# A change to a kernel

A Trainium2 kernel in Tile. Each change is traced through the code before it is run; then its result is given, and at the end why.

## The inputs

From the reference program:

~~~python
D_MODEL = 1024
BATCH = 1
SEQ = 1024
DEPTH = 1
CHUNK = 64
SGU_BLOCK = 128
SGU_WIDTH = D_MODEL
SGU_GROUPS = 8
SGU_GROUP_DIM = SGU_WIDTH // SGU_GROUPS
RWKV_HEAD = 64
RWKV_WIDTH = D_MODEL
RWKV_HEADS = RWKV_WIDTH // RWKV_HEAD
DECAY_LORA = max(32, int(round(1.8 * D_MODEL ** 0.5 / 32)) * 32)
ICLR_LORA = max(32, int(round(1.8 * D_MODEL ** 0.5 / 32)) * 32)
GATE_LORA = max(32, int(round(0.6 * D_MODEL ** 0.8 / 32)) * 32)
D_FF = int(round(8 * D_MODEL / 3 / 128)) * 128
CONV_WIDTH = 3
LN_EPS = 1e-5
GN_EPS = 64e-5
ALPHA = (2.0 * DEPTH) ** 0.25
BETA = (8.0 * DEPTH) ** -0.25
SHIFT_W = 3 * RWKV_WIDTH + DECAY_LORA + ICLR_LORA + GATE_LORA
IN_COLS = 2 * SGU_WIDTH + SHIFT_W + 2 * D_MODEL
IN_SPLITS = [SGU_WIDTH, 2 * SGU_WIDTH, 2 * SGU_WIDTH + SHIFT_W]
RWKV_SPLITS = [RWKV_WIDTH, 2 * RWKV_WIDTH, 3 * RWKV_WIDTH, 3 * RWKV_WIDTH + DECAY_LORA,
               3 * RWKV_WIDTH + DECAY_LORA + ICLR_LORA]
_first_inputs = setup_inputs
~~~

The reference program's inputs, by name, type and shape:

~~~text
x: float32 [1, 1024, 1024]
ln_in_g: float32 [1024]
ln_in_b: float32 [1024]
w_in: float32 [1, 1024, 7456]
b_gate: float32 [1, 2048]
mu_shift: float32 [1, 3360]
sgu_ln_g: float32 [1, 1024]
sgu_ln_b: float32 [1, 1024]
w_s: float32 [1, 8, 128, 128]
b_s: float32 [1, 8, 128]
w0: float32 [1, 1024]
w2: float32 [1, 64, 1024]
a0: float32 [1, 1024]
a2: float32 [1, 64, 1024]
g2: float32 [1, 160, 1024]
k_k: float32 [1, 1024]
k_a: float32 [1, 1024]
r_k: float32 [1, 16, 64]
lnx_g: float32 [1, 1024]
lnx_b: float32 [1, 1024]
w_o: float32 [1, 1024, 1024]
ln1_g: float32 [1, 1024]
ln1_b: float32 [1, 1024]
w_up: float32 [1, 1024, 5376]
conv_w: float32 [1, 3, 2688]
conv_b: float32 [1, 2688]
w_down: float32 [1, 2688, 1024]
ln2_g: float32 [1, 1024]
ln2_b: float32 [1, 1024]
~~~

## The kernel

This version passes the check below. Parts that the changes do not touch are left out, as marked.

~~~python
from contextlib import ExitStack
import numpy as np
import concourse.bass as bass
from concourse import mybir
from concourse._compat import with_exitstack
from concourse.masks import make_identity
F32 = mybir.dt.float32
F32R = mybir.dt.float32r
AF = mybir.ActivationFunctionType
ALU = mybir.AluOpType
AX = mybir.AxisListType
P = 128
D = 1024
S = 1024
HT = 512
KT = 8
NCH = 8
NPAIR = 8
FF = 2688
NF = FF // P
GRP = 3
ALPHA = 2.0 ** 0.25
LN_EPS = 1e-5
GN_EPS = 64e-5
DECAY_C = float(np.exp(-0.5))
C_W0, C_A0, C_KK, C_KA, C_RK, C_LG, C_LB = (8 * i for i in range(7))
C_BGA, C_BGB, C_MUR, C_MUK, C_MUV = (56 + 8 * i for i in range(5))
C_MUL = 96
C_LNG, C_LNB, C_L1G, C_L1B = 99, 107, 115, 123
C_SLG, C_SLB = 131, 139
C_CW = 147
C_CB = C_CW + 3 * NF
NPAR = C_CB + NF
T_U, T_V, T_R, T_K, T_VAL, T_L, T_GA, T_GB = 0, 8, 16, 24, 32, 40, 43, 51
@with_exitstack
def hybrid_block(ctx: ExitStack, tc, x, w_in, pars, rows, bs, ws, lor, w_o, w_up, w_dn, out):
    nc = tc.nc
    V, A, G, T = nc.vector, nc.scalar, nc.gpsimd, nc.tensor
    const = ctx.enter_context(tc.tile_pool(name="const", bufs=1))
    dram = ctx.enter_context(tc.tile_pool(name="dram", bufs=1, space=bass.MemoryType.DRAM))
    tiny = ctx.enter_context(tc.tile_pool(name="tiny", bufs=4))
    xl_d = dram.tile([KT, P, D], F32, name="xl_d")
    v_d = dram.tile([KT, P, KT, P], F32, name="v_d")
    m_d = dram.tile([KT, P, S], F32, name="m_d")
    a_d = [dram.tile([64, 1040], F32, name=f"a_d{i}") for i in range(2)]
    y_d = [dram.tile([64, 1040], F32, name=f"y_d{i}") for i in range(2)]
    x_d = [dram.tile([64, 1040], F32, name=f"x_d{i}") for i in range(2)]
    ident = const.tile([P, P], F32, name="ident")
    make_identity(nc, ident)
    par = const.tile([P, NPAR], F32, name="par")
    nc.sync.dma_start(par, pars)
    omu = const.tile([P, 27], F32, name="omu")
    V.tensor_scalar(omu, par[:, C_MUR:C_MUR + 27], -1.0, 1.0, ALU.mult, ALU.add)
    oka = const.tile([P, 8], F32, name="oka")
    V.tensor_scalar(oka, par[:, C_KA:C_KA + 8], -0.5, 1.0, ALU.mult, ALU.add)
    hpar = const.tile([P, 40], F32, name="hpar")
    for i, b in enumerate((C_W0, C_A0, C_KA, C_BGA, C_BGB)):
        V.tensor_scalar(hpar[:, 8 * i:8 * i + 8], par[:, b:b + 8], 0.5, None, ALU.mult)
    eps_ln = const.tile([P, 1], F32, name="eps_ln")
    G.memset(eps_ln, LN_EPS)
    eps_gn = const.tile([P, 1], F32, name="eps_gn")
    G.memset(eps_gn, GN_EPS)
    tri = const.tile([P, P], F32, name="tri")
# ... lines 64 to 66 left out
    bones = const.tile([P, P], F32R, name="bones")
    V.tensor_copy(bones, tri)
    cm = const.tile([P, P], F32, name="cm")
    V.scalar_tensor_tensor(cm, tri, -1.0 / 64.0, ident, ALU.mult, ALU.add)
    ones = const.tile([P, P], F32, name="ones")
# ... lines 72 to 74 left out
        rs = slice(64 * q, 64 * q + 64)
        G.affine_select(out=tri[rs, 0:64], in_=tri[rs, 0:64], pattern=[[1, 64]], compare_op=ALU.is_gt,
                        fill=0.0, base=0, channel_multiplier=-1)
        G.affine_select(out=tri[rs, 64:128], in_=tri[rs, 64:128], pattern=[[1, 64]], compare_op=ALU.is_ge,
                        fill=0.0, base=0, channel_multiplier=-1)
    bmsk = const.tile([P, 64], F32, name="bmsk")
    G.memset(bmsk, 1.0)
    for q in range(2):
        rs = slice(64 * q, 64 * q + 64)
        G.affine_select(out=bmsk[rs].rearrange("p (b i) -> p b i", i=16), in_=bmsk[rs].rearrange("p (b i) -> p b i", i=16),
                        pattern=[[-16, 4], [0, 16]], compare_op=ALU.is_ge, fill=0.0, base=-16, channel_multiplier=1)
    smask = const.tile([P, P], F32, name="smask")
    G.memset(smask, 1.0)
    G.memset(smask.rearrange("p (c t) -> p c t", t=64)[:, :, 0:1], 0.0)
    def rstd_of(var, eps, scale=1.0, n=1, tag="rs"):
        s = tiny.tile([P, n], F32, name="rs_s", tag=tag + "s")
        A.activation(s, var, AF.Sqrt, bias=eps, scale=scale)
        r = tiny.tile([P, n], F32, name="rs_r", tag=tag + "r")
        V.reciprocal(r, s)
        return r
    def normalize(dst, src):
        st = tiny.tile([P, 2, 6], F32, name="ln_st")
        for q in range(2):
            V.bn_stats(st[:, q, :], src[:, q * HT:(q + 1) * HT])
        mv = tiny.tile([P, 2], F32, name="ln_mv")
        V.bn_aggr(mv, st)
        r = rstd_of(mv[:, 1:2], eps_ln)
        V.tensor_scalar(dst, src, mv[:, 0:1], r, ALU.subtract, ALU.mult)
    def layer_norm(dst, src, g_bc, b_bc):
        normalize(dst, src)
        V.tensor_tensor(dst, dst, g_bc, ALU.mult)
        G.tensor_tensor(dst, dst, b_bc, ALU.add)
    def split(hi, lo, raw, hi_eng="a", lo_eng="g"):
        if hi_eng == "a":
            A.copy(hi, raw)
        else:
            V.tensor_copy(hi, raw)
        (G if lo_eng == "g" else V).tensor_tensor(lo, raw, hi.bitcast(F32), ALU.subtract)
    def mm3(ps, lh, ll, rh, rl, first, last):
        T.matmul(ps, lh, rh, start=first, stop=False)
        T.matmul(ps, lh, rl, start=False, stop=False)
        T.matmul(ps, ll, rh, start=False, stop=last)
    def pool(name, bufs, space=None, side=None):
        kw = {} if space is None else {"space": space}
        return tc.tile_pool(name=name, bufs=bufs, side=side, reuse_waits="tile", **kw)
    PSUM = bass.MemoryType.PSUM
    st_w, st_s, st_t, st_m, st_l = (ExitStack() for _ in range(5))
    tpool = st_t.enter_context(pool("tpool", 1, side="right"))
    xh = [tpool.tile([P, KT, HT], F32R, name=f"xh{h}") for h in range(2)]
    xlo = [tpool.tile([P, KT, HT], F32R, name=f"xlo{h}") for h in range(2)]
    wp = st_w.enter_context(pool("wp", 2))
    sp = st_s.enter_context(pool("sp", 2))
    ps_m = st_m.enter_context(pool("ps_m", 2, PSUM))
    def load_w(t):
        wr = wp.tile([P, D], F32, name="wr", bufs=1)
        nc.sync.dma_start(wr, w_in[t])
        wh = wp.tile([P, D], F32R, name="wh")
        wl = wp.tile([P, D], F32R, name="wl")
        split(wh, wl, wr)
        return wh, wl
    def gemm(w, h, m=P):
        ps = ps_m.tile([P, HT], F32, name="ps")
        for k in range(KT):
            mm3(ps[0:m, :], w[0][:, k * P:k * P + m], w[1][:, k * P:k * P + m],
                xh[h][:, k, :], xlo[h][:, k, :], k == 0, k == KT - 1)
        return ps
    def shifted(pl, dst, ps, prev, mu, om, m=P):
        sh = pl.tile([P, HT + 1], F32, name="sh")
        if prev is None:
            G.memset(sh[0:m, 0:1], 0.0)
        else:
            G.tensor_copy(sh[0:m, 0:1], prev[0:m, :])
        A.mul(sh[0:m, 1:HT + 1], ps[0:m, :], mu[0:m])
        V.scalar_tensor_tensor(dst, ps[0:m, :], om[0:m], sh[0:m, 0:HT], ALU.mult, ALU.add)
        if prev is not None:
            return None
        cr = tiny.tile([P, 1], F32, name="shc")
        G.tensor_copy(cr[0:m, :], sh[0:m, HT:HT + 1])
        return cr
    lo_p = st_l.enter_context(pool("lora", 1))
    wst_w = lo_p.tile([P, S], F32R, name="wst_w")
    wst_a = lo_p.tile([P, S], F32R, name="wst_a")
    gd0 = lo_p.tile([P, S], F32, name="gd0")
    gd1 = lo_p.tile([96, S], F32R, name="gd1")
    wl_, prevs = [], [None] * 3
    def lora(i, h, ps):
        m = (P, P, 32)[i]
        hs = slice(h * HT, (h + 1) * HT)
        sl = gd0[:, hs] if i == 1 else aw.tile([m, HT], F32, name="gd")
# ... lines 164 to 171 left out
        lo = aw.tile([m, HT], F32, name="gdl")
        for rs, dst in parts:
            V.tensor_copy(dst[rs, hs], sl[rs])
            V.tensor_tensor(lo[rs], sl[rs], dst[rs, hs].bitcast(F32), ALU.subtract)
        mv_ = aw.tile([P, HT], F32, name="gdm")
# ... lines 177 to 186 left out
    with ExitStack() as st:
        aw = st.enter_context(pool("aw", 3))
        ps_t = st.enter_context(pool("ps_ta", 4, PSUM))
        def ln_norm(n):
            xt = aw.tile([P, D], F32, name="xt", bufs=6)
            nc.sync.dma_start(xt, x[n * P:(n + 1) * P, :])
            st_ = tiny.tile([P, 2, 6], F32, name="ln_st")
            for q in range(2):
                V.bn_stats(st_[:, q, :], xt[:, q * HT:(q + 1) * HT])
            mv = tiny.tile([P, 2], F32, name="ln_mv")
            V.bn_aggr(mv, st_)
            r = rstd_of(mv[:, 1:2], eps_ln)
            V.scalar_tensor_tensor(mv[:, 0:1], mv[:, 0:1], -1.0, r, ALU.mult, ALU.mult)
            A.activation(xt, xt, AF.Identity, bias=mv[:, 0:1], scale=r)
            nc.sync.dma_start(xl_d[n], xt)
            return xt
        def ln_spread(n, xt):
            h, off = n // 4, (n % 4) * P
            for q in range(2):
                pt = ps_t.tile([P, 4, P], F32, name="pt")
                xf = aw.tile([P, 4, P], F32, name="xf")
                for k in range(4):
                    kk = 4 * q + k
                    T.transpose(pt[:, k, :], xt[:, kk * P:(kk + 1) * P], ident)
                for k in range(4):
                    gk = par[:, C_LNG + 4 * q + k:C_LNG + 4 * q + k + 1]
                    bk_ = par[:, C_LNB + 4 * q + k:C_LNB + 4 * q + k + 1]
                    if q:
                        A.activation(xf[:, k, :], pt[:, k, :], AF.Identity, bias=bk_, scale=gk)
                    else:
                        V.tensor_scalar(xf[:, k, :], pt[:, k, :], gk, bk_, ALU.mult, ALU.add)
                dh = xh[h][:, 4 * q:4 * q + 4, off:off + P]
                V.tensor_copy(dh, xf)
                (G if q else V).tensor_tensor(xlo[h][:, 4 * q:4 * q + 4, off:off + P], xf, dh.bitcast(F32), ALU.subtract)
        SK = 2
# ... lines 222 to 234 left out
        zrow = aw.tile([64, 1040], F32, name="zrow", bufs=1)
# ... lines 236 to 239 left out
    with ExitStack() as st:
        ep = st.enter_context
# ... lines 242 to 244 left out
        sm = ep(pool("sm", 2))
        ps_p = ep(pool("ps_p", 3, PSUM))
        ps_c = ep(pool("ps_c", 2, PSUM))
        ps_y = ep(pool("ps_y", 1, PSUM))
        def ftile(tag="f", dt=F32):
            return fp.tile([P, HT], dt, name=tag, tag=tag, bufs={"f": 5, "ff": 2}[tag])
        def stile():
            return sp.tile([P, HT], F32, name="fs")
        vst = sp.tile([P, HT], F32, name="fv")[:, 0:6 * KT * KT].rearrange("p (n c s) -> p n c s", n=KT, c=KT)
        vmv = const.tile([P, KT, 2], F32, name="vmv")
        vrs = const.tile([P, KT], F32, name="vrs")
        gen = {}
        HD = (slice(0, 64), slice(64, 128))
        def c8(t):
            return t.rearrange("p (c t) -> p c t", t=64)
        def stage_g(p, nm):
            base, mc = {"k": (T_K, 1), "r": (T_R, 0), "v": (T_VAL, 2)}[nm]
            w = load_w(base + p)
            prev = None
            for h in range(2):
                ps = gemm(w, h)
                dst = b2p.tile([P, HT], F32, name="t_" + nm)
                prev = shifted(b1, dst, ps, prev, par[:, C_MUR + 8 * mc + p:C_MUR + 8 * mc + p + 1],
                               omu[:, 8 * mc + p:8 * mc + p + 1])
                gen[nm, p, h] = dst
            if nm == "v":
                raw = b1.tile([P, 3, P], F32, name="lraw")
                nc.sync.dma_start(raw, lor[p][:, 0:3, :])
                g0w = b2p.tile([P, P], F32, name="g0w")
                nc.sync.dma_start(g0w, lor[p][:, 3, :])
                wah = b1.tile([P, 2, P], F32R, name="wah")
                wal = b1.tile([P, P], F32R, name="wal")
                g1w = b2p.tile([96, P], F32R, name="g1w")
                V.tensor_copy(wah, raw[:, 0:2, :])
                for i in range(2):
                    V.tensor_tensor(wal[HD[i]], raw[HD[i], i, :], wah[HD[i], i, :].bitcast(F32), ALU.subtract)
                V.tensor_copy(g1w, raw[0:96, 2, :])
                V.tensor_tensor(g1w[64:96], raw[64:96, 2, :], g1w[64:96].bitcast(F32), ALU.subtract)
                gen["lw", p] = wah, wal, g0w, g1w
        def head_sum(ps, t):
            th, tl = ftile(dt=F32R), ftile(dt=F32R)
            A.copy(th, t)
            G.tensor_tensor(tl, t, th.bitcast(F32), ALU.subtract)
            T.matmul(ps, bones, th, start=True, stop=False)
            T.matmul(ps, bones, tl, start=False, stop=True)
        def stage_a(p, h):
# ... lines 291 to 296 left out
            pk = ps_p.tile([P, HT], F32, name="pp")
# ... lines 298 to 303 left out
            psw = ps_p.tile([P, HT], F32, name="pp")
            psa = ps_p.tile([P, HT], F32, name="pp")
# ... lines 306 to 316 left out
            gam = b2p.tile([P, NCH, 65], F32, name="gam")
# ... lines 318 to 321 left out
            ar = [b2p.tile([P, NCH, 2, 64], F32, name=f"ar{hd}") for hd in range(2)]
            bk = b1.tile([P, NCH, 2, 64], F32, name="bk")
# ... lines 324 to 335 left out
            nb = b2p.tile([P, NCH, 2, 64], F32, name="nb")
            for hd in range(2):
                rs = HD[hd]
                ot = HD[1 - hd]
                for q in range(2):
                    pg = ps_p.tile([P, 4, 2, 64], F32, name="pp")
# ... lines 342 to 352 left out
            bkt = b2p.tile([P, NCH, P], F32, name="bkt")
            for q in range(2):
                pb = ps_p.tile([P, 4, P], F32, name="pp")
# ... lines 356 to 358 left out
            sv = [b2p.tile([P, NCH, 64], F32, name=f"sv{hd}") for hd in range(2)]
            pv = ps_p.tile([P, NCH, 64], F32, name="pp")
# ... lines 361 to 369 left out
            psb = ps_p.tile([P, HT], F32, name="pp")
            head_sum(psb, bo)
            bv = b2p.tile([P, HT], F32, name="bv")
            V.tensor_tensor(bv, psb, v, ALU.mult)
            gen["u", p, h] = (ar, bkt, sv, nb, gam, bv)
        def stage_b(p, h):
            nb = gen["u", p, h][3]
            i = h
            da = b1.tile([64, 16, 16], F32, name="da")
            nc.sync.dma_start(da, a_d[i][:, 0:1024].rearrange("u (s t) -> u s t", t=64)[:, :, 0:16])
            yd = b1.tile([64, 16, 16], F32, name="yd")
            E = V
            E.tensor_copy(yd, da)
            E.memset(yd.rearrange("u s t -> u (s t)")[:, 0:256:17], 1.0)
            for s in range(1, 15):
                n = 15 - s
                tm = b1.tile([64, 64], F32, name="tm", bufs=2)
# ... lines 387 to 390 left out
            xd = b1.tile([64, 16, 16], F32, name="xd")
            E.tensor_copy(xd, yd.rearrange("u s t -> u t s"))
            y1 = b1.tile([P, NCH, 64], F32, name="iy")
            x1 = b1.tile([P, NCH, 64], F32, name="ix")
# ... lines 395 to 399 left out
            def prod(lhs, rhs):
                pr = ps_p.tile([P, NCH, 64], F32, name="pp")
                for c in range(NCH):
                    for rs in HD:
                        T.matmul(pr[rs, c, :], lhs[rs, c], rhs[rs, c], start=True, stop=True)
                return pr
            rw = b1.tile([P, NCH, 64], F32, name="ir")
            V.tensor_tensor(rw, prod(nb[:, :, 0, :], x1), bmsk.unsqueeze(1).to_broadcast([P, NCH, 64]), ALU.mult)
            y = y1
            for k in range(3):
                yn = (b2p if k == 2 else b1).tile([P, NCH, 64], F32, name="y3" if k == 2 else "ix")
                V.tensor_tensor(yn, prod(rw, y), y1, ALU.add)
                y = yn
            y3 = y
            gen["y3", p, h] = y3
        carry = {}
        def stage_chain(p, h):
            ar, bkt, sv, nb, gam, bv = gen["u", p, h]
            y3 = gen["y3", p, h]
            for hd in range(2):
                rs = HD[hd]
                if h == 0:
                    G.memset(sv[hd][rs, 0, :], 0.0)
                else:
                    G.tensor_copy(sv[hd][rs, 0, :], carry[p][rs, :])
            py = ps_y.tile([P, NCH, 64], F32, name="py")
            for c in range(NCH):
                lastc = h == 1 and c == NCH - 1
                px = ps_c.tile([P, 64], F32, name="pc")
                for hd in range(2):
                    T.matmul(px[HD[hd], :], ar[hd][:, c, 0, :], sv[hd][:, c, :], start=True, stop=True)
                xs = sm.tile([P, 64], F32, name="xs")
                V.tensor_copy(xs, px)
                for hd in range(2):
                    T.matmul(py[HD[hd], c, :], ar[hd][:, c, 1, :], sv[hd][:, c, :], start=True, stop=False)
                if not lastc:
                    sgm = sm.tile([P, 64], F32, name="sgm")
                    for hd in range(2):
                        rs = HD[hd]
                        G.tensor_scalar(sgm[rs, :], sv[hd][rs, c, :], gam[rs, c, 64:65], None, ALU.mult)
                pu = ps_c.tile([P, 64], F32, name="pc")
                for rs in HD:
                    T.matmul(pu[rs, :], y3[rs, c, :], xs[rs, :], start=True, stop=True)
                V.tensor_copy(sv[0][HD[0], c, :], pu[HD[0], :])
                V.tensor_copy(sv[1][HD[1], c, :], pu[HD[1], :])
                if not lastc:
                    pst = ps_c.tile([P, 64], F32, name="pc")
                    for hd in range(2):
                        T.matmul(pst[HD[hd], :], bkt[:, c, HD[hd]], sv[hd][:, c, :], start=True, stop=True)
                    if c == NCH - 1:
                        cr = sm.tile([P, 64], F32, name="cr", bufs=1)
                        carry[p] = cr
                        V.scalar_tensor_tensor(cr, pst, gam[:, c, 64:65], sgm, ALU.mult, ALU.add)
                    else:
                        for hd in range(2):
                            rs = HD[hd]
                            V.scalar_tensor_tensor(sv[hd][rs, c + 1, :], pst[rs, :], gam[rs, c, 64:65], sgm[rs, :],
                                                   ALU.mult, ALU.add)
                for hd in range(2):
                    rs = HD[hd]
                    T.matmul(py[rs, c, :], nb[rs, c, 1, :], sv[hd][rs, c, :], start=False, stop=True)
            yq = ftile("ff")
            A.activation(yq, py.rearrange("p c t -> p (c t)"), AF.Square)
            ssq = tiny.tile([P, NCH], F32, name="ssq")
            V.tensor_reduce(ssq, c8(yq), AX.X, ALU.add)
            rg = rstd_of(ssq, eps_gn, scale=1.0 / 64.0, n=NCH, tag="gn")
            yn = ftile("ff")
            V.tensor_tensor(c8(yn), py, rg.unsqueeze(2).to_broadcast([P, NCH, 64]), ALU.mult)
            gen["yn", p, h] = c8(yn)
        def stage_fin(p, h):
            yn, (_, _, g0w, g1w), bv = gen["yn", p, h], gen["lw", p], gen["u", p, h][5]
            pc = lambda base: par[:, base + p:base + p + 1]
            hs = slice(h * HT, (h + 1) * HT)
            pt = ps_p.tile([P, HT], F32, name="pp")
            for c in range(NCH):
                for rs in HD:
                    T.matmul(pt[rs, c * 64:c * 64 + 64], yn[rs, c, :], ident[rs, rs], start=True, stop=True)
            yf = ftile("ff")
            A.activation(yf, pt, AF.Identity, bias=pc(C_LB), scale=pc(C_LG))
            G.tensor_tensor(yf, yf, bv, ALU.add)
            psg = ps_p.tile([P, HT], F32, name="pp")
            T.matmul(psg, g0w, gd0[:, hs], start=True, stop=False)
            T.matmul(psg, g1w, gd1[:, hs], start=False, stop=True)
            yb = sp.tile([P, HT], F32, name="yb")
            V.tensor_tensor(yb, yf, psg, ALU.mult)
            gen["yb", p, h] = yb
        def stage_v(c):
            w = load_w(T_V + c)
            ps = [gemm(w, h) for h in range(2)]
            for h in range(2):
                tg = stile()
                A.activation(tg, ps[h], AF.Gelu)
                pt = ps_m.tile([P, 4, P], F32, name="ps")
# ... lines 493 to 499 left out
        def stage_vstat():
            for n in range(KT):
                V.bn_aggr(vmv[:, n, :], vst[:, n, :, :])
            A.activation(vrs, vmv[:, :, 1], AF.Sqrt, bias=eps_ln)
            V.reciprocal(vrs, vrs)
        def stage_u(p):
            wu = load_w(T_U + p)
            wst = sp.tile([P, P], F32, name="wst", bufs=1)
            nc.scalar.dma_start(wst, ws[p])
            bsb = sp.tile([P, P], F32, name="bsb", bufs=1)
            nc.scalar.dma_start(bsb, bs[p:p + 1, :].partition_broadcast(P))
            gus = []
            for h in range(2):
                pu = gemm(wu, h)
                gu = sp.tile([P, HT], F32, name="gu")
                A.activation(gu, pu, AF.Gelu)
                gus.append(gu)
            vts = []
            for h in range(2):
                vt = sp.tile([P, HT], F32, name="fv").rearrange("p (n c) -> p n c", c=P)
                nc.scalar.dma_start(vt, v_d[p][:, 4 * h:4 * h + 4, :])
                for n in range(4):
                    m = 4 * h + n
                    V.tensor_scalar(vt[:, n, :], vt[:, n, :], vmv[:, m, 0:1], vrs[:, m:m + 1], ALU.subtract, ALU.mult)
                vts.append(vt)
            gen["sgu", p] = gus, vts, wst, bsb
        def stage_z(p):
            gus, vts, wst, bsb = gen["sgu", p]
            pw = ps_m.tile([P, P], F32, name="ps")
            T.transpose(pw, wst, ident)
            wsT = sp.tile([P, P], F32, name="wst", bufs=1)
            A.copy(wsT[0:64, :], pw[0:64, :])
            A.copy(wsT[64:128, 64:128], pw[64:128, 64:128])
            G.memset(wsT[64:128, 0:64], 0.0)
            pr = ps_m.tile([P, P], F32, name="ps")
            T.matmul(pr, ones, wsT, start=True, stop=True)
            V.scalar_tensor_tensor(bsb, pr, par[:, C_SLB + p:C_SLB + p + 1], bsb, ALU.mult, ALU.add)
            for h in range(2):
                pz = ps_m.tile([P, 4, P], F32, name="ps")
                for n in range(4):
                    T.matmul(pz[:, n, :], vts[h][:, n, :], wsT, start=True, stop=True)
                z = stile()
                V.scalar_tensor_tensor(z.rearrange("p (n c) -> p n c", c=P), pz, par[:, C_SLG + p:C_SLG + p + 1],
                                       bsb.unsqueeze(1).to_broadcast([P, 4, P]), ALU.mult, ALU.add)
                G.tensor_tensor(gus[h], gus[h], z, ALU.mult)
        def stage_ga(p):
            gus = gen["sgu", p][0]
            wg = load_w(T_GA + p)
            for h in range(2):
                pg = gemm(wg, h)
                ga = stile()
                A.activation(ga, pg, AF.Tanh, bias=hpar[:, 24 + p:25 + p], scale=0.5)
                V.scalar_tensor_tensor(gus[h], ga, 1.0, gus[h], ALU.add, ALU.mult)
        def stage_gb(p):
            gus = gen["sgu", p][0]
            wb = load_w(T_GB + p)
            for h in range(2):
                pb = gemm(wb, h)
                gb = stile()
                A.activation(gb, pb, AF.Tanh, bias=hpar[:, 32 + p:33 + p], scale=0.5)
                V.scalar_tensor_tensor(gb, gb, 1.0, gen["yb", p, h], ALU.add, ALU.mult)
                V.tensor_tensor(gus[h], gus[h], gb, ALU.add)
                if p + 1 < NPAIR:
                    nc.scalar.dma_start(m_d[p][:, h * HT:(h + 1) * HT], gus[h])
            return gus
        NU = 2 * NPAIR
        for nm in "krv":
# ... lines 567 to 574 left out
        for u in range(NU):
# ... lines 576 to 592 left out
            else:
                stage_gb(p - 1)
            stage_fin(p, h)
            if h == 1 and p + 2 < NPAIR:
                stage_g(p + 2, "k")
                stage_g(p + 2, "r")
        stage_u(NPAIR - 1)
        stage_z(NPAIR - 1)
        stage_ga(NPAIR - 1)
        gus = stage_gb(NPAIR - 1)
    st_l.close()
    st_t.close()
    xp = ctx.enter_context(pool("xp", 1, side="right"))
    x1h = [xp.tile([P, KT, HT], F32R, name=f"x1h{h}") for h in range(2)]
    x1l = [xp.tile([P, KT, HT], F32R, name=f"x1l{h}") for h in range(2)]
    acc = [xp.tile([P, D], F32, name=f"acc{n}") for n in range(KT)]
    with ExitStack() as st:
        wop = st.enter_context(pool("wop", 1))
        ps_o = st.enter_context(pool("ps_o", 3, PSUM))
        ps_t = st.enter_context(pool("ps_to", 3, PSUM))
        woh = [wop.tile([P, D], F32R, name=f"woh{k}") for k in range(KT)]
        wol = [wop.tile([P, D], F32R, name=f"wol{k}") for k in range(KT)]
        for k in range(KT):
            wr = wop.tile([P, D], F32, name="wor", bufs=2)
            nc.sync.dma_start(wr, w_o[k * P:(k + 1) * P, :])
            split(woh[k], wol[k], wr, lo_eng="v" if k % 2 else "g")
        bx = [wop.tile([P, D], F32, name=f"bx{i}") for i in range(2)]
        for i in range(2):
            nc.scalar.dma_start(bx[i], rows[i:i + 1, :].partition_broadcast(P))
            A.mul(bx[i], bx[i], ALPHA)
        C7 = (KT - 1) * P
        for n in range(KT):
            h, off = n // 4, (n % 4) * P
            mr = wp.tile([P, KT, P], F32, name="wr", bufs=1)
            nc.sync.dma_start(mr[:, 0:KT - 1, :], m_d[0:KT - 1, :, n * P:(n + 1) * P].rearrange("k p t -> p k t"))
            mh = wp.tile([P, D], F32R, name="wh")
            ml = wp.tile([P, D], F32R, name="wl")
            split(mh[:, 0:C7], ml[:, 0:C7], mr.rearrange("p k t -> p (k t)")[:, 0:C7], lo_eng="v")
            split(mh[:, C7:D], ml[:, C7:D], gus[h][:, off:off + P], hi_eng="v", lo_eng="v")
            nc.scalar.dma_start(acc[n], xl_d[n])
            G.tensor_tensor(acc[n], acc[n], bx[0], ALU.mult)
            G.tensor_tensor(acc[n], acc[n], bx[1], ALU.add)
            for j in range(2):
                js = slice(j * HT, (j + 1) * HT)
                po = ps_o.tile([P, HT], F32, name="po")
                for k in range(KT):
                    ks = slice(k * P, (k + 1) * P)
                    mm3(po, mh[:, ks], ml[:, ks], woh[k][:, js], wol[k][:, js], k == 0, k == KT - 1)
                V.scalar_tensor_tensor(acc[n][:, js], po, 0.5, acc[n][:, js], ALU.mult, ALU.add)
            normalize(acc[n], acc[n])
            for q in range(2):
                pt = ps_t.tile([P, 4, P], F32, name="pt2")
                xf = wop.tile([P, 4, P], F32, name="xf2", bufs=2)
                for k in range(4):
                    kk = 4 * q + k
                    T.transpose(pt[:, k, :], acc[n][:, kk * P:(kk + 1) * P], ident)
                for k in range(4):
                    kk = 4 * q + k
                    A.activation(xf[:, k, :], pt[:, k, :], AF.Identity, bias=par[:, C_L1B + kk:C_L1B + kk + 1],
                                 scale=par[:, C_L1G + kk:C_L1G + kk + 1])
                dh = x1h[h][:, 4 * q:4 * q + 4, off:off + P]
                V.tensor_copy(dh, xf)
                V.tensor_tensor(x1l[h][:, 4 * q:4 * q + 4, off:off + P], xf, dh.bitcast(F32), ALU.subtract)
    st_m.close()
    st_s.close()
    st_w.close()
    with ExitStack() as st:
        ep = st.enter_context
        fw = ep(pool("fw", 2))
        fs = ep(pool("fs", 2))
        hp = ep(pool("hp", GRP + 1))
        ps_u = ep(pool("ps_u", 4, PSUM))
        ps_d = ep(pool("ps_d", 4, PSUM))
        def load2(src, nm, bufs):
            wr = fw.tile([P, D], F32, name="wr2")
            nc.sync.dma_start(wr, src)
            wh = fw.tile([P, D], F32R, name=nm + "h", bufs=bufs)
            wl = fw.tile([P, D], F32R, name=nm + "l", bufs=bufs)
            split(wh, wl, wr)
            return wh, wl
        def up(w, h):
            ps = ps_u.tile([P, HT], F32, name="pu")
            for k in range(KT):
                mm3(ps, w[0][:, k * P:(k + 1) * P], w[1][:, k * P:(k + 1) * P],
                    x1h[h][:, k, :], x1l[h][:, k, :], k == 0, k == KT - 1)
            return ps
        bc = [fs.tile([P, D], F32, name=f"bf{i}", bufs=1) for i in range(4)]
        for g in range(NF // GRP):
            hh, hl, wd = [], [], []
            for f in range(g * GRP, (g + 1) * GRP):
                wg = load2(w_up[f], "fu", 3)
                wv = load2(w_up[NF + f], "fu", 3)
                wd.append(load2(w_dn[f * P:(f + 1) * P, :], "fd", GRP))
                th = hp.tile([P, S], F32R, name="th")
                tl = hp.tile([P, S], F32R, name="tl")
                gb = fs.tile([P, S + 2], F32, name="gb", bufs=1)
                G.memset(gb[:, 0:2], 0.0)
                cw = lambda i: par[:, C_CW + i * NF + f:C_CW + i * NF + f + 1]
                ts = []
                for h in range(2):
                    pg = up(wg, h)
                    A.copy(gb[:, 2 + h * HT:2 + (h + 1) * HT], pg)
                    t0 = fs.tile([P, HT], F32, name="t0", bufs=3)
                    A.activation(t0, pg, AF.Identity, bias=par[:, C_CB + f:C_CB + f + 1], scale=cw(2))
                    V.scalar_tensor_tensor(t0, gb[:, 1 + h * HT:1 + (h + 1) * HT], cw(1), t0, ALU.mult, ALU.add)
                    V.scalar_tensor_tensor(t0, gb[:, h * HT:(h + 1) * HT], cw(0), t0, ALU.mult, ALU.add)
                    A.activation(t0, t0, AF.Gelu)
                    ts.append(t0)
                for h in range(2):
                    hs = slice(h * HT, (h + 1) * HT)
                    pv = up(wv, h)
                    V.tensor_tensor(ts[h], ts[h], pv, ALU.mult)
                    V.tensor_copy(th[:, hs], ts[h])
                    G.tensor_tensor(tl[:, hs], ts[h], th[:, hs].bitcast(F32), ALU.subtract)
                hh.append(th)
                hl.append(tl)
            if g == 0:
                for i in range(4):
                    nc.scalar.dma_start(bc[i], rows[2 + i:3 + i, :].partition_broadcast(P))
                for i in range(2):
                    A.mul(bc[i], bc[i], ALPHA)
                for n in range(KT):
                    V.tensor_tensor(acc[n], acc[n], bc[0], ALU.mult)
                    (V if n % 2 else G).tensor_tensor(acc[n], acc[n], bc[1], ALU.add)
            for n in range(KT):
                ns = slice(n * P, (n + 1) * P)
                for j in range(2):
                    js = slice(j * HT, (j + 1) * HT)
                    po = ps_d.tile([P, HT], F32, name="pd")
                    for i in range(GRP):
                        mm3(po, hh[i][:, ns], hl[i][:, ns], wd[i][0][:, js], wd[i][1][:, js], i == 0, i == GRP - 1)
                    V.tensor_tensor(acc[n][:, js], acc[n][:, js], po, ALU.add)
                if g == NF // GRP - 1:
                    layer_norm(acc[n], acc[n], bc[2], bc[3])
                    nc.sync.dma_start(out[n * P:(n + 1) * P, :], acc[n])
def _col_tiles(w):
    k, c = w.shape
    n = (c + P - 1) // P
    if n * P != c:
        w = np.concatenate([w, np.zeros((k, n * P - c), w.dtype)], 1)
    return np.ascontiguousarray(w.reshape(k // P, P, n, P).transpose(2, 1, 0, 3).reshape(n, P, (k // P) * P))
def _cols(v):
    v = np.asarray(v).reshape(-1)
    n = (v.size + P - 1) // P
    v = np.concatenate([v, np.zeros(n * P - v.size, v.dtype)])
    return v.reshape(n, P).T
def _layout(inp):
    g = {k: np.asarray(v) for k, v in inp.items()}
    w_in = g["w_in"][0]
# ... lines 742 to 749 left out
    rows = [g["ln_in_g"], g["ln_in_b"], g["ln1_g"][0], g["ln1_b"][0],
            g["ln2_g"][0], g["ln2_b"][0]]
    c = np.ascontiguousarray
    w2, a2, g2 = g["w2"][0], g["a2"][0], g["g2"][0]
    lor = np.stack([np.tile(w2, (2, 1)), np.tile(a2, (2, 1)), np.tile(g2[P:160], (4, 1)), g2[0:P]])
# ... lines 755 to 763 left out
        _col_tiles(c(g["w_up"][0])),
        c(g["w_down"][0]),
    ]
def kernel(**inputs):
# ... lines 768 to 772 left out
    for i, a in enumerate(_layout(inputs)):
        arrays[f"in_{i}_dram"] = a
        args.append(nc.dram_tensor(f"in_{i}_dram", a.shape, mybir.dt.from_np(a.dtype), kind="ExternalInput").ap())
    args.append(nc.dram_tensor("out_0_dram", (S, D), F32, kind="ExternalOutput").ap())
# ... lines 777 to 781 left out
~~~

## The check

Each version is built for the chip and then run in the instruction-level simulator with its race detector on. The run must end, and the outputs must be finite and agree with the reference within bounds. A version can fail by a data race, a semaphore race, a deadlock, NaN or inf, wrong values, a read of memory that it has not written, or a refusal by the build. The simulator fills memory that was never written with NaN and refuses most reads of bytes that still belong to an earlier tile. Tile gives a tile its slot at its first write; tiles of one tag take their slots in the order in which the code first writes them, while other ready work may be reordered; a deadlock over slots is found when the kernel is built.

## Change 1, to the kernel above

~~~diff
--- before.py
+++ after.py
@@ -22,6 +22,8 @@
 ALPHA = 2.0 ** 0.25
 LN_EPS = 1e-5
 GN_EPS = 64e-5
+NOSYNC = mybir.DependencyInfo(mybir.DependencyClass.NoSync, mybir.DependencyReason.DATA)
+SYNC = mybir.DependencyInfo(mybir.DependencyClass.Sync, mybir.DependencyReason.DATA)
 DECAY_C = float(np.exp(-0.5))
 C_W0, C_A0, C_KK, C_KA, C_RK, C_LG, C_LB = (8 * i for i in range(7))
 C_BGA, C_BGB, C_MUR, C_MUK, C_MUV = (56 + 8 * i for i in range(5))
@@ -92,18 +94,20 @@
         r = tiny.tile([P, n], F32, name="rs_r", tag=tag + "r")
         V.reciprocal(r, s)
         return r
-    def normalize(dst, src):
+    def ln_stats(src):
         st = tiny.tile([P, 2, 6], F32, name="ln_st")
         for q in range(2):
             V.bn_stats(st[:, q, :], src[:, q * HT:(q + 1) * HT])
         mv = tiny.tile([P, 2], F32, name="ln_mv")
         V.bn_aggr(mv, st)
-        r = rstd_of(mv[:, 1:2], eps_ln)
+        return mv, rstd_of(mv[:, 1:2], eps_ln)
+    def ln_scale(src):
+        mv, r = ln_stats(src)
+        V.scalar_tensor_tensor(mv[:, 0:1], mv[:, 0:1], -1.0, r, ALU.mult, ALU.mult)
+        return r, mv[:, 0:1]
+    def normalize(dst, src):
+        mv, r = ln_stats(src)
         V.tensor_scalar(dst, src, mv[:, 0:1], r, ALU.subtract, ALU.mult)
-    def layer_norm(dst, src, g_bc, b_bc):
-        normalize(dst, src)
-        V.tensor_tensor(dst, dst, g_bc, ALU.mult)
-        G.tensor_tensor(dst, dst, b_bc, ALU.add)
     def split(hi, lo, raw, hi_eng="a", lo_eng="g"):
         if hi_eng == "a":
             A.copy(hi, raw)
@@ -125,18 +129,20 @@
     wp = st_w.enter_context(pool("wp", 2))
     sp = st_s.enter_context(pool("sp", 2))
     ps_m = st_m.enter_context(pool("ps_m", 2, PSUM))
-    def load_w(t):
+    def load_w(t, src=None):
         wr = wp.tile([P, D], F32, name="wr", bufs=1)
-        nc.sync.dma_start(wr, w_in[t])
+        nc.sync.dma_start(wr, w_in[t] if src is None else src)
         wh = wp.tile([P, D], F32R, name="wh")
         wl = wp.tile([P, D], F32R, name="wl")
         split(wh, wl, wr)
         return wh, wl
-    def gemm(w, h, m=P):
-        ps = ps_m.tile([P, HT], F32, name="ps")
+    def gemm(w, h, m=P, xs=None, ps=None):
+        if ps is None:
+            ps = ps_m.tile([P, HT], F32, name="ps")
+        th, tl = (xh, xlo) if xs is None else xs
         for k in range(KT):
             mm3(ps[0:m, :], w[0][:, k * P:k * P + m], w[1][:, k * P:k * P + m],
-                xh[h][:, k, :], xlo[h][:, k, :], k == 0, k == KT - 1)
+                th[h][:, k, :], tl[h][:, k, :], k == 0, k == KT - 1)
         return ps
     def shifted(pl, dst, ps, prev, mu, om, m=P):
         sh = pl.tile([P, HT + 1], F32, name="sh")
@@ -190,14 +196,8 @@
         def ln_norm(n):
             xt = aw.tile([P, D], F32, name="xt", bufs=6)
             nc.sync.dma_start(xt, x[n * P:(n + 1) * P, :])
-            st_ = tiny.tile([P, 2, 6], F32, name="ln_st")
-            for q in range(2):
-                V.bn_stats(st_[:, q, :], xt[:, q * HT:(q + 1) * HT])
-            mv = tiny.tile([P, 2], F32, name="ln_mv")
-            V.bn_aggr(mv, st_)
-            r = rstd_of(mv[:, 1:2], eps_ln)
-            V.scalar_tensor_tensor(mv[:, 0:1], mv[:, 0:1], -1.0, r, ALU.mult, ALU.mult)
-            A.activation(xt, xt, AF.Identity, bias=mv[:, 0:1], scale=r)
+            r, nm = ln_scale(xt)
+            A.activation(xt, xt, AF.Identity, bias=nm, scale=r)
             nc.sync.dma_start(xl_d[n], xt)
             return xt
         def ln_spread(n, xt):
@@ -413,6 +413,9 @@
             y3 = y
             gen["y3", p, h] = y3
         carry = {}
+        def order(op, deps, how):
+            for d in deps:
+                tc.add_manual_dep(op.ins, d.ins.name, how, reason="row groups of one bank in turn")
         def stage_chain(p, h):
             ar, bkt, sv, nb, gam, bv = gen["u", p, h]
             y3 = gen["y3", p, h]
@@ -422,58 +425,68 @@
                     G.memset(sv[hd][rs, 0, :], 0.0)
                 else:
                     G.tensor_copy(sv[hd][rs, 0, :], carry[p][rs, :])
-            py = ps_y.tile([P, NCH, 64], F32, name="py")
+            py = ps_y.tile([P, NCH // 2, P], F32, name="py")
+            def close(c, hd, deps):
+                rs, ms = HD[hd], []
+                for q in range(2):
+                    m = T.matmul(py[HD[q], c // 2, rs], nb[rs, c - 1 + q, 1, :], sv[hd][rs, c - 1 + q, :],
+                                 start=False, stop=c == NCH - 1 and hd == 1)
+                    order(m, deps, SYNC)
+                    ms.append(m)
+                return ms
             for c in range(NCH):
-                lastc = h == 1 and c == NCH - 1
                 px = ps_c.tile([P, 64], F32, name="pc")
                 for hd in range(2):
                     T.matmul(px[HD[hd], :], ar[hd][:, c, 0, :], sv[hd][:, c, :], start=True, stop=True)
+                if c and c % 2 == 0:
+                    close(c - 1, 1, upd)
                 xs = sm.tile([P, 64], F32, name="xs")
-                V.tensor_copy(xs, px)
+                A.copy(xs, px)
+                yo = py[HD[c % 2], c // 2, :]
                 for hd in range(2):
-                    T.matmul(py[HD[hd], c, :], ar[hd][:, c, 1, :], sv[hd][:, c, :], start=True, stop=False)
-                if not lastc:
-                    sgm = sm.tile([P, 64], F32, name="sgm")
-                    for hd in range(2):
-                        rs = HD[hd]
-                        G.tensor_scalar(sgm[rs, :], sv[hd][rs, c, :], gam[rs, c, 64:65], None, ALU.mult)
+                    T.matmul(yo[:, HD[hd]], ar[hd][:, c, 1, :], sv[hd][:, c, :],
+                             start=c < 2 and hd == 0, stop=False)
+                sgm = sm.tile([P, 64], F32, name="sgm")
+                for hd in range(2):
+                    rs = HD[hd]
+                    A.mul(sgm[rs, :], sv[hd][rs, c, :], gam[rs, c, 64:65])
                 pu = ps_c.tile([P, 64], F32, name="pc")
                 for rs in HD:
                     T.matmul(pu[rs, :], y3[rs, c, :], xs[rs, :], start=True, stop=True)
                 V.tensor_copy(sv[0][HD[0], c, :], pu[HD[0], :])
                 V.tensor_copy(sv[1][HD[1], c, :], pu[HD[1], :])
-                if not lastc:
-                    pst = ps_c.tile([P, 64], F32, name="pc")
+                ys = close(c, 0, []) if c % 2 else []
+                pst = ps_c.tile([P, 64], F32, name="pc")
+                for hd in range(2):
+                    m = T.matmul(pst[HD[hd], :], bkt[:, c, HD[hd]], sv[hd][:, c, :], start=True, stop=True)
+                    order(m, ys, NOSYNC)
+                if c == NCH - 1:
+                    cr = sm.tile([P, 64], F32, name="cr", bufs=1)
+                    carry[p] = cr
+                    upd = [V.scalar_tensor_tensor(cr, pst, gam[:, c, 64:65], sgm, ALU.mult, ALU.add)]
+                    close(c, 1, upd)
+                else:
+                    upd = []
                     for hd in range(2):
-                        T.matmul(pst[HD[hd], :], bkt[:, c, HD[hd]], sv[hd][:, c, :], start=True, stop=True)
-                    if c == NCH - 1:
-                        cr = sm.tile([P, 64], F32, name="cr", bufs=1)
-                        carry[p] = cr
-                        V.scalar_tensor_tensor(cr, pst, gam[:, c, 64:65], sgm, ALU.mult, ALU.add)
-                    else:
-                        for hd in range(2):
-                            rs = HD[hd]
-                            V.scalar_tensor_tensor(sv[hd][rs, c + 1, :], pst[rs, :], gam[rs, c, 64:65], sgm[rs, :],
-                                                   ALU.mult, ALU.add)
-                for hd in range(2):
-                    rs = HD[hd]
-                    T.matmul(py[rs, c, :], nb[rs, c, 1, :], sv[hd][rs, c, :], start=False, stop=True)
+                        rs = HD[hd]
+                        upd.append(V.scalar_tensor_tensor(sv[hd][rs, c + 1, :], pst[rs, :], gam[rs, c, 64:65],
+                                                          sgm[rs, :], ALU.mult, ALU.add))
             yq = ftile("ff")
-            A.activation(yq, py.rearrange("p c t -> p (c t)"), AF.Square)
+            yf = py.rearrange("p c n -> p (c n)")
+            A.activation(yq, yf, AF.Square)
             ssq = tiny.tile([P, NCH], F32, name="ssq")
             V.tensor_reduce(ssq, c8(yq), AX.X, ALU.add)
             rg = rstd_of(ssq, eps_gn, scale=1.0 / 64.0, n=NCH, tag="gn")
             yn = ftile("ff")
-            V.tensor_tensor(c8(yn), py, rg.unsqueeze(2).to_broadcast([P, NCH, 64]), ALU.mult)
-            gen["yn", p, h] = c8(yn)
+            V.tensor_tensor(c8(yn), c8(yf), rg.unsqueeze(2).to_broadcast([P, NCH, 64]), ALU.mult)
+            gen["yn", p, h] = yn
         def stage_fin(p, h):
             yn, (_, _, g0w, g1w), bv = gen["yn", p, h], gen["lw", p], gen["u", p, h][5]
             pc = lambda base: par[:, base + p:base + p + 1]
             hs = slice(h * HT, (h + 1) * HT)
             pt = ps_p.tile([P, HT], F32, name="pp")
-            for c in range(NCH):
-                for rs in HD:
-                    T.matmul(pt[rs, c * 64:c * 64 + 64], yn[rs, c, :], ident[rs, rs], start=True, stop=True)
+            for i in range(4):
+                T.transpose(pt[:, i * P:(i + 1) * P], yn[:, i * P:(i + 1) * P], ident)
             yf = ftile("ff")
             A.activation(yf, pt, AF.Identity, bias=pc(C_LB), scale=pc(C_LG))
             G.tensor_tensor(yf, yf, bv, ALU.add)
@@ -525,17 +538,17 @@
             gen["sgu", p] = gus, vts, wst, bsb
         def stage_z(p):
             gus, vts, wst, bsb = gen["sgu", p]
-            pw = ps_m.tile([P, P], F32, name="ps")
+            pw = ps_p.tile([P, P], F32, name="pp")
             T.transpose(pw, wst, ident)
             wsT = sp.tile([P, P], F32, name="wst", bufs=1)
             A.copy(wsT[0:64, :], pw[0:64, :])
             A.copy(wsT[64:128, 64:128], pw[64:128, 64:128])
             G.memset(wsT[64:128, 0:64], 0.0)
-            pr = ps_m.tile([P, P], F32, name="ps")
+            pr = ps_p.tile([P, P], F32, name="pp")
             T.matmul(pr, ones, wsT, start=True, stop=True)
             V.scalar_tensor_tensor(bsb, pr, par[:, C_SLB + p:C_SLB + p + 1], bsb, ALU.mult, ALU.add)
             for h in range(2):
-                pz = ps_m.tile([P, 4, P], F32, name="ps")
+                pz = ps_p.tile([P, 4, P], F32, name="pp")
                 for n in range(4):
                     T.matmul(pz[:, n, :], vts[h][:, n, :], wsT, start=True, stop=True)
                 z = stile()
@@ -598,28 +611,40 @@
                 stage_g(p + 2, "r")
         stage_u(NPAIR - 1)
         stage_z(NPAIR - 1)
-        stage_ga(NPAIR - 1)
-        gus = stage_gb(NPAIR - 1)
     st_l.close()
-    st_t.close()
-    xp = ctx.enter_context(pool("xp", 1, side="right"))
-    x1h = [xp.tile([P, KT, HT], F32R, name=f"x1h{h}") for h in range(2)]
-    x1l = [xp.tile([P, KT, HT], F32R, name=f"x1l{h}") for h in range(2)]
-    acc = [xp.tile([P, D], F32, name=f"acc{n}") for n in range(KT)]
     with ExitStack() as st:
         wop = st.enter_context(pool("wop", 1))
         ps_o = st.enter_context(pool("ps_o", 3, PSUM))
         ps_t = st.enter_context(pool("ps_to", 3, PSUM))
-        woh = [wop.tile([P, D], F32R, name=f"woh{k}") for k in range(KT)]
-        wol = [wop.tile([P, D], F32R, name=f"wol{k}") for k in range(KT)]
-        for k in range(KT):
-            wr = wop.tile([P, D], F32, name="wor", bufs=2)
-            nc.sync.dma_start(wr, w_o[k * P:(k + 1) * P, :])
-            split(woh[k], wol[k], wr, lo_eng="v" if k % 2 else "g")
-        bx = [wop.tile([P, D], F32, name=f"bx{i}") for i in range(2)]
+        woh, wol = [None] * KT, [None] * KT
+        for nm in "raw l0 l1 l2 l3 xf h7 h0 h1 h2 h3 h4 l4 l5 l6 h5 l7 h6".split():
+            if nm == "raw":
+                raws = [wop.tile([P, D], F32, name="wor", bufs=4) for _ in range(4)]
+            elif nm == "xf":
+                xfs = [wop.tile([P, 4, P], F32, name="xf2", bufs=2) for _ in range(2)]
+            else:
+                (woh if nm[0] == "h" else wol)[int(nm[1])] = wop.tile([P, D], F32R, name="wo" + nm)
+        def load_wo(ks):
+            for k in ks:
+                wr = raws[k] if k < 4 else wop.tile([P, D], F32, name="wor", bufs=4)
+                nc.sync.dma_start(wr, w_o[k * P:(k + 1) * P, :])
+                split(woh[k], wol[k], wr, hi_eng="v" if k % 2 else "a", lo_eng="v" if k % 2 else "g")
+        L = NPAIR - 1
+        load_wo((0, 1))
+        load_wo((2, 3))
+        stage_ga(L)
+        load_wo((4, 5))
+        gus = stage_gb(L)
+        load_wo((6, 7))
+        bx = [wop.tile([P, D], F32, name="wor", bufs=4) for i in range(2)]
         for i in range(2):
             nc.scalar.dma_start(bx[i], rows[i:i + 1, :].partition_broadcast(P))
             A.mul(bx[i], bx[i], ALPHA)
+        st_t.close()
+        xp = ctx.enter_context(pool("xp", 1, side="right"))
+        x1h = [xp.tile([P, KT, HT], F32R, name=f"x1h{h}") for h in range(2)]
+        x1l = [xp.tile([P, KT, HT], F32R, name=f"x1l{h}") for h in range(2)]
+        acc = [xp.tile([P, D], F32, name=f"acc{n}") for n in range(KT)]
         C7 = (KT - 1) * P
         for n in range(KT):
             h, off = n // 4, (n % 4) * P
@@ -640,9 +665,12 @@
                     mm3(po, mh[:, ks], ml[:, ks], woh[k][:, js], wol[k][:, js], k == 0, k == KT - 1)
                 V.scalar_tensor_tensor(acc[n][:, js], po, 0.5, acc[n][:, js], ALU.mult, ALU.add)
             normalize(acc[n], acc[n])
+            if n == KT - 1:
+                wg0, wv0 = load_w(0, w_up[0]), load_w(0, w_up[NF])
+                up0 = [gemm(wg0, 0, xs=(x1h, x1l))]
             for q in range(2):
                 pt = ps_t.tile([P, 4, P], F32, name="pt2")
-                xf = wop.tile([P, 4, P], F32, name="xf2", bufs=2)
+                xf = xfs[q] if n == 0 else wop.tile([P, 4, P], F32, name="xf2", bufs=2)
                 for k in range(4):
                     kk = 4 * q + k
                     T.transpose(pt[:, k, :], acc[n][:, kk * P:(kk + 1) * P], ident)
@@ -653,15 +681,15 @@
                 dh = x1h[h][:, 4 * q:4 * q + 4, off:off + P]
                 V.tensor_copy(dh, xf)
                 V.tensor_tensor(x1l[h][:, 4 * q:4 * q + 4, off:off + P], xf, dh.bitcast(F32), ALU.subtract)
-    st_m.close()
+            if n == KT - 1:
+                up0.append(gemm(wv0, 0, xs=(x1h, x1l)))
     st_s.close()
-    st_w.close()
     with ExitStack() as st:
         ep = st.enter_context
         fw = ep(pool("fw", 2))
         fs = ep(pool("fs", 2))
         hp = ep(pool("hp", GRP + 1))
-        ps_u = ep(pool("ps_u", 4, PSUM))
+        ps_u = ep(pool("ps_u", 2, PSUM))
         ps_d = ep(pool("ps_d", 4, PSUM))
         def load2(src, nm, bufs):
             wr = fw.tile([P, D], F32, name="wr2")
@@ -670,18 +698,32 @@
             wl = fw.tile([P, D], F32R, name=nm + "l", bufs=bufs)
             split(wh, wl, wr)
             return wh, wl
-        def up(w, h):
-            ps = ps_u.tile([P, HT], F32, name="pu")
-            for k in range(KT):
-                mm3(ps, w[0][:, k * P:(k + 1) * P], w[1][:, k * P:(k + 1) * P],
-                    x1h[h][:, k, :], x1l[h][:, k, :], k == 0, k == KT - 1)
-            return ps
-        bc = [fs.tile([P, D], F32, name=f"bf{i}", bufs=1) for i in range(4)]
+        def up(w, h, own=False):
+            return gemm(w, h, xs=(x1h, x1l), ps=ps_u.tile([P, HT], F32, name="pu") if own else None)
+        def load_bc(i0):
+            bc = [fs.tile([P, D], F32, name=f"bf{i}", bufs=1) for i in range(2)]
+            for i in range(2):
+                nc.scalar.dma_start(bc[i], rows[i0 + i:i0 + i + 1, :].partition_broadcast(P))
+            return bc
+        def finish(n, bc):
+            mv, r = ln_stats(acc[n])
+            nm = tiny.tile([P, 1], F32, name="ln_nm", tag="rss")
+            V.scalar_tensor_tensor(nm, mv[:, 0:1], -1.0, r, ALU.mult, ALU.mult)
+            cut = HT if n < KT - 1 else 704
+            for j, js in enumerate((slice(0, cut), slice(cut, D))):
+                aj = acc[n][:, js]
+                if j or n < KT - 1:
+                    A.activation(aj, aj, AF.Identity, bias=nm, scale=r)
+                else:
+                    V.tensor_scalar(aj, aj, mv[:, 0:1], r, ALU.subtract, ALU.mult)
+                (G if j else V).tensor_tensor(aj, aj, bc[0][:, js], ALU.mult)
+                (V if n == KT - 1 and not j else G).tensor_tensor(aj, aj, bc[1][:, js], ALU.add)
+                nc.sync.dma_start(out[n * P:(n + 1) * P, js], aj)
         for g in range(NF // GRP):
             hh, hl, wd = [], [], []
             for f in range(g * GRP, (g + 1) * GRP):
-                wg = load2(w_up[f], "fu", 3)
-                wv = load2(w_up[NF + f], "fu", 3)
+                wg = load2(w_up[f], "fu", 2) if f else wg0
+                wv = load_w(0, w_up[NF + f]) if f else wv0
                 wd.append(load2(w_dn[f * P:(f + 1) * P, :], "fd", GRP))
                 th = hp.tile([P, S], F32R, name="th")
                 tl = hp.tile([P, S], F32R, name="tl")
@@ -690,7 +732,7 @@
                 cw = lambda i: par[:, C_CW + i * NF + f:C_CW + i * NF + f + 1]
                 ts = []
                 for h in range(2):
-                    pg = up(wg, h)
+                    pg = up(wg, h, True) if f or h else up0[0]
                     A.copy(gb[:, 2 + h * HT:2 + (h + 1) * HT], pg)
                     t0 = fs.tile([P, HT], F32, name="t0", bufs=3)
                     A.activation(t0, pg, AF.Identity, bias=par[:, C_CB + f:C_CB + f + 1], scale=cw(2))
@@ -700,20 +742,21 @@
                     ts.append(t0)
                 for h in range(2):
                     hs = slice(h * HT, (h + 1) * HT)
-                    pv = up(wv, h)
+                    pv = up(wv, h) if f or h else up0[1]
                     V.tensor_tensor(ts[h], ts[h], pv, ALU.mult)
                     V.tensor_copy(th[:, hs], ts[h])
                     G.tensor_tensor(tl[:, hs], ts[h], th[:, hs].bitcast(F32), ALU.subtract)
                 hh.append(th)
                 hl.append(tl)
             if g == 0:
-                for i in range(4):
-                    nc.scalar.dma_start(bc[i], rows[2 + i:3 + i, :].partition_broadcast(P))
+                bc = load_bc(2)
                 for i in range(2):
                     A.mul(bc[i], bc[i], ALPHA)
                 for n in range(KT):
                     V.tensor_tensor(acc[n], acc[n], bc[0], ALU.mult)
                     (V if n % 2 else G).tensor_tensor(acc[n], acc[n], bc[1], ALU.add)
+            if g == NF // GRP - 1:
+                bc = load_bc(4)
             for n in range(KT):
                 ns = slice(n * P, (n + 1) * P)
                 for j in range(2):
@@ -723,8 +766,9 @@
                         mm3(po, hh[i][:, ns], hl[i][:, ns], wd[i][0][:, js], wd[i][1][:, js], i == 0, i == GRP - 1)
                     V.tensor_tensor(acc[n][:, js], acc[n][:, js], po, ALU.add)
                 if g == NF // GRP - 1:
-                    layer_norm(acc[n], acc[n], bc[2], bc[3])
-                    nc.sync.dma_start(out[n * P:(n + 1) * P, :], acc[n])
+                    finish(n, bc)
+    st_m.close()
+    st_w.close()
 def _col_tiles(w):
     k, c = w.shape
     n = (c + P - 1) // P
~~~

### Trace

1. The hunks in diff order.
 - `NOSYNC` and `SYNC` are new constants.
 - `ln_stats`, `ln_scale` and `normalize` split the layer norm; `layer_norm` goes.
 - `load_w` takes `src`; `gemm` takes `xs` and `ps`.
 - `stage_chain`: `py` becomes [128,4,128], with chunk parity on partitions and head on columns. Start flags, `close` and manual dependencies are new; `xs` and `sgm` move to ScalarE; the final `pst` and `cr` always run.
 - `stage_fin`: four full transposes.
 - `stage_z`: PSUM tag "ps" becomes "pp".
 - The output projection opens before the last `stage_ga`/`stage_gb`. Tag "wor" has 4 slots and also carries `bx`; `st_t.close()` comes later.
 - The first two up-projections run early into `ps_m`; `ps_m` and `wp` live to the end; `ps_u` falls to 2; `bc` has two tiles; `finish` writes halves.

2. Layout of `py`. `yo = py[HD[c % 2], c // 2, :]` puts chunk 0 on partitions 0-63, columns 0-127; chunk 1 on 64-127, same columns; chunk 7 on 64-127, columns 384-511. Each 64-column group is one head, so `c8(yq)` reduced over X gives one sum per token and head, 8 per partition, matching `ssq`. Transposing block i puts (head, value) on partitions and tokens 128i to 128i+127 on columns: the layout the old 64x64 products gave `pt`. All operands are fp32.

3. Are partial sums lost through the start flags? Chunk 0, head 0 has start=True and clears quadrants 0 and 1 of the bank; chunk 1, head 0 clears quadrants 2 and 3, where this unit has written nothing. Chunk 0, head 1 finds its columns clear and overwrites; chunk 2 does so at columns 128-255. M is 64, exactly two quadrants, so no bits are set on unnamed partitions. `close` then adds where bits are set. The clear-by-bank-and-quadrant rule of the Trainium skill's PSUM page is met, given that same-bank TensorE accesses of a tensor keep queue order.

4. Does `close` add the right products? At c=1, `close(1, 0, [])` uses q=0 with `nb[rs, 0]`, `sv[0][rs, 0]` and q=1 with index 1, both after `V.tensor_copy(sv[0][HD[0], c, :], pu...)`. At c=2, `close(c - 1, 1, upd)` adds head 1 for chunks 0 and 1. At c=7 head 0 and then head 1 close chunks 6 and 7. Updates write only slot c+1, so slots c-1 and c still hold their values. Every chunk and head is added once.

5. Head 0 uses rows 0-63 and head 1 rows 64-127, and now both write both partition halves of one bank. Can they overlap? The skill's PSUM page says two row tiles writing one bank and quadrant collide. The chain at odd c: `order(m, ys, NOSYNC)` queues `pst` behind `ys`; matmuls complete in program order (TensorE page); the `upd` operations read `pst`; `order(m, deps, SYNC)` makes head 1 wait for them. So head 0 has finished writing.

6. The opposite turn: head 1 of c=1, issued in trip 2, against head 0 in trip 3. The `ar` product of chunk 3 follows the head 1 matmuls in bank order and reads `sv[0]` chunk 3. `V.tensor_copy(sv[0][HD[0], c, :], ...)` overwrites that operand, so it waits for the product; `close(3, 0, [])` reads the copy. Head 1 is done by then. The `ar` matmuls have K=128 and occupy both row halves, so they are not a rival 64-row tile. Between units `py` has one slot, released by its readers.

7. `upd` is set in trip 0 and first read in trip 2, after trip 1 replaced it. In trip 7 it holds the one `cr` operation. For h=1 nobody reads that `cr`; its single slot waits for the h=0 carry's readers, which come at the start of that chain. `gam` and `bkt` have index 7. `A.mul` with a [64,1] scale and `A.copy` from PSUM are legal ScalarE operations.

8. `stage_z` takes "pp" tiles one after another, each evacuated before reuse; the last call is still inside the block that owns `ps_p`. No cycle of slots forms.

9. Tail of the mixer. `stage_ga(L)` and `stage_gb(L)` read `xh`, `xlo` (open until `st_t.close()`), `gus` and `yb` in `sp`, and `hpar`. The name list yields h0-h7 and l0-l7 once each. "wor" is first written in the order raws 0-3, k=4-7, then `bx`: each needs a slot whose earlier `split` reads are already emitted. PSUM banks: 2+3+3=8.

10. Early up-projection. At n=7 `wg0` takes one `wh`/`wl` slot and `wv0` the slot of the last `mh`/`ml`, whose matmuls precede it. `x1h[0]`, `x1l[0]` were filled at n=0 to 3. `up0` holds both `ps_m` slots; f=0 consumes `up0[0]` and `up0[1]` before or without needing `up(wv, 1)`. Later `load_w` tiles follow finished `wg0`/`wv0` uses. PSUM: 2+2+4=8.

11. Space in the feed-forward: `wp` 20480, `fw` 49152, `fs` about 18464, `hp` 32768, `xp` 98304, in all 219168; printed `const` and `tiny` add about 5900, giving some 225060 bytes. Is that too much? The old projection phase held `wp` 20480, `sp` about 17400, `wop` 86016, `xp` 98304: 222200 before the same constants, so about 228100 was accepted. The new projection's `wop` is also 65536+16384+4096=86016. It fits.

12. `finish`: `nm` is -mean·r, and `mv` stays unmodified for the VectorE branch at n=7. Cuts 704 and 320 cover 1024. `load_bc(4)` supplies rows 4 and 5, `load_bc(2)` rows 2 and 3; the single slots are refilled after g=0's reads.

13. The omitted lines, stage calls in the unit loop among them, were not judged. The riskiest new access is head 1's accumulation into the quadrants head 0 just wrote; `order(m, deps, SYNC)`, with the `NOSYNC` edge on `pst`, closes it. What is left is whether the builder takes these manual edges as written. The forecast is a pass.

Verdict before the run: it passes the check (chance of passing: 83 in 100).

### Result

The version passed the check.

## Why change 1 passed

A near version failed with a data race:

~~~text
PsumBankConflict: PSUM bank conflict (core 0): PE WRITE(py_1803) and the earlier PE WRITE(py_1803) both use PSUM bank 7, partitions 64-95, and nothing orders them: the earlier instruction is PE instruction #885 and engine PE is only synchronized with PE instructions through #874. PSUM collision: two Tensor Engine matmuls from different row tiles (stationary operands at SBUF partitions 0 and 64, tiling mode 64x64) write the same PSUM bank quadrant (partitions 64-127 and 64-127) without ordering. The PE array runs different row tiles of one tiling mode concurrently; on trn2 this is NRT error 1004 (PSUM_COLLISION) at 4 or more fp32 columns per matmul and silently wrong sums at 1-2 columns.
[cut]
~~~

From that version to this one:

~~~diff
--- before.py
+++ after.py
@@ -24,4 +24,5 @@
 GN_EPS = 64e-5
 NOSYNC = mybir.DependencyInfo(mybir.DependencyClass.NoSync, mybir.DependencyReason.DATA)
+SYNC = mybir.DependencyInfo(mybir.DependencyClass.Sync, mybir.DependencyReason.DATA)
 DECAY_C = float(np.exp(-0.5))
 C_W0, C_A0, C_KK, C_KA, C_RK, C_LG, C_LB = (8 * i for i in range(7))
@@ -413,8 +414,7 @@
             gen["y3", p, h] = y3
         carry = {}
-        def follow(later, earlier):
-            for a in later:
-                for b in earlier:
-                    tc.add_manual_dep(a.ins, b.ins.name, NOSYNC, reason="order of row groups")
+        def order(op, deps, how):
+            for d in deps:
+                tc.add_manual_dep(op.ins, d.ins.name, how, reason="row groups of one bank in turn")
         def stage_chain(p, h):
             ar, bkt, sv, nb, gam, bv = gen["u", p, h]
@@ -427,13 +427,18 @@
                     G.tensor_copy(sv[hd][rs, 0, :], carry[p][rs, :])
             py = ps_y.tile([P, NCH // 2, P], F32, name="py")
-            def close(c, hd):
-                rs = HD[hd]
-                return [T.matmul(py[HD[q], c // 2, rs], nb[rs, c - 1 + q, 1, :], sv[hd][rs, c - 1 + q, :],
-                                 start=False, stop=c == NCH - 1 and hd == 1) for q in range(2)]
+            def close(c, hd, deps):
+                rs, ms = HD[hd], []
+                for q in range(2):
+                    m = T.matmul(py[HD[q], c // 2, rs], nb[rs, c - 1 + q, 1, :], sv[hd][rs, c - 1 + q, :],
+                                 start=False, stop=c == NCH - 1 and hd == 1)
+                    order(m, deps, SYNC)
+                    ms.append(m)
+                return ms
             for c in range(NCH):
-                lastc = h == 1 and c == NCH - 1
                 px = ps_c.tile([P, 64], F32, name="pc")
                 for hd in range(2):
                     T.matmul(px[HD[hd], :], ar[hd][:, c, 0, :], sv[hd][:, c, :], start=True, stop=True)
+                if c and c % 2 == 0:
+                    close(c - 1, 1, upd)
                 xs = sm.tile([P, 64], F32, name="xs")
                 A.copy(xs, px)
@@ -442,9 +447,8 @@
                     T.matmul(yo[:, HD[hd]], ar[hd][:, c, 1, :], sv[hd][:, c, :],
                              start=c < 2 and hd == 0, stop=False)
-                if not lastc:
-                    sgm = sm.tile([P, 64], F32, name="sgm")
-                    for hd in range(2):
-                        rs = HD[hd]
-                        A.mul(sgm[rs, :], sv[hd][rs, c, :], gam[rs, c, 64:65])
+                sgm = sm.tile([P, 64], F32, name="sgm")
+                for hd in range(2):
+                    rs = HD[hd]
+                    A.mul(sgm[rs, :], sv[hd][rs, c, :], gam[rs, c, 64:65])
                 pu = ps_c.tile([P, 64], F32, name="pc")
                 for rs in HD:
@@ -452,21 +456,20 @@
                 V.tensor_copy(sv[0][HD[0], c, :], pu[HD[0], :])
                 V.tensor_copy(sv[1][HD[1], c, :], pu[HD[1], :])
-                ys = close(c, 0) if c % 2 else []
+                ys = close(c, 0, []) if c % 2 else []
                 pst = ps_c.tile([P, 64], F32, name="pc")
-                ms = [T.matmul(pst[HD[hd], :], bkt[:, c, HD[hd]], sv[hd][:, c, :], start=True, stop=True)
-                      for hd in range(2)]
-                follow(ms, ys)
-                if c % 2:
-                    follow(close(c, 1), ms)
-                if not lastc:
-                    if c == NCH - 1:
-                        cr = sm.tile([P, 64], F32, name="cr", bufs=1)
-                        carry[p] = cr
-                        V.scalar_tensor_tensor(cr, pst, gam[:, c, 64:65], sgm, ALU.mult, ALU.add)
-                    else:
-                        for hd in range(2):
-                            rs = HD[hd]
-                            V.scalar_tensor_tensor(sv[hd][rs, c + 1, :], pst[rs, :], gam[rs, c, 64:65], sgm[rs, :],
-                                                   ALU.mult, ALU.add)
+                for hd in range(2):
+                    m = T.matmul(pst[HD[hd], :], bkt[:, c, HD[hd]], sv[hd][:, c, :], start=True, stop=True)
+                    order(m, ys, NOSYNC)
+                if c == NCH - 1:
+                    cr = sm.tile([P, 64], F32, name="cr", bufs=1)
+                    carry[p] = cr
+                    upd = [V.scalar_tensor_tensor(cr, pst, gam[:, c, 64:65], sgm, ALU.mult, ALU.add)]
+                    close(c, 1, upd)
+                else:
+                    upd = []
+                    for hd in range(2):
+                        rs = HD[hd]
+                        upd.append(V.scalar_tensor_tensor(sv[hd][rs, c + 1, :], pst[rs, :], gam[rs, c, 64:65],
+                                                          sgm[rs, :], ALU.mult, ALU.add))
             yq = ftile("ff")
             yf = py.rearrange("p c n -> p (c n)")
~~~

The place most likely to break is `py`. In the passing kernel, head rows 0-63 wrote only partitions 0-63 through `py[rs, c, :]`, and rows 64-127 only 64-127. Now `close` lets both 64-row tiles write both halves of one bank.

The Trainium skill's PSUM page gives the rule: software must synchronise different row tiles writing the same bank and quadrant. The message says the same. The TensorE page's "strict FIFO" completion sits awkwardly beside the message's concurrent row tiles, and queue order alone did not satisfy the checker.

The near version had only `NOSYNC` edges: `follow(ms, ys)`, then `follow(close(c, 1), ms)`. These put the `pst` matmuls between the heads without any wait. The message reports bank 7, row tiles at 0 and 64, partitions 64-127, PE synchronised only through #874 while the earlier write is #885. The pair is likely the q=1 matmuls of `close(c, 0)` and `close(c, 1)`.

Here `order(m, ys, NOSYNC)` keeps `pst` behind head 0, the `upd` operations on VectorE read `pst`, and `order(m, deps, SYNC)` makes head 1 wait for them. Removing `lastc` gives the last trip its `cr` operation to wait on too. The reverse turn is held by data: `close(c, 0, [])` reads the `sv` that `V.tensor_copy` overwrote after the `ar` product. The simulator pass does not prove the chip's behaviour.

The trace in hindsight. The forecast was right. Step 5 decided it, naming the row-tile collision and the chain through `pst` and `upd`; step 6 covered the reverse turn. One false phrase, in step 1: "`finish` writes halves"; for n=7 the pieces are 704 and 320 columns, as step 12 gives. The space sums recount: 219168 bytes for the feed-forward, 86016 for `wop`, about 222200 for the old projection. The result settles step 13's doubt whether the builder takes the manual edges. Step 11 leaned on the old phase having been accepted, and the unit-loop calls were left out.

To carry over. When a change lets matmuls from different row tiles of one tiling mode write the same PSUM bank and quadrant, check for a wait between them, such as one through another engine's result, or an explicit drain; an order-only edge on the TensorE queue did not pass here.
